# Hybrid attention layer: forgetting attention, retention, memory attention, gated output projections

A Trainium2 kernel in Tile, and a series of changes to it. Each change is traced through the code, then its result is given.

`projection` works through the tokens in three thirds: `a_parts` or `a_sums` writes seven high and low operand pairs into the `ho` tiles, and the weight groups multiply them in up to seven parts, `p0` to `p6`, in the groups traced here with one unit per pair of token tiles and one for the sample tile. TensorE accumulates in PSUM, ScalarE and VectorE evacuate and split values into `F32R` pairs, GpSimd takes a share of the elementwise work, and DMAs carry the results to DRAM scratch tensors. The lists in `todo` weave the preparation of the next operands between these parts, with temporaries from `pw`, whose tags have two slots unless `bufs` says otherwise. Later phases load the scratch tensors for forgetting attention, retention, memory attention and the output projection. Tile derives waits from the tiles' reads and writes and from the slots of each tag.

## The inputs

The reference program's inputs, by name, type and shape:

~~~text
x_prompt: float32 [1, 2048, 1024]
x_sample: float32 [8, 16, 1024]
mem_prompt: float32 [1, 256, 1024]
cache_fox_k: float32 [1, 8, 2048, 8, 64]
cache_fox_v: float32 [1, 8, 2048, 8, 64]
cache_fox_logf: float32 [1, 8, 2048, 8]
state_ret: float32 [1, 8, 4, 128, 256]
cache_mem_k: float32 [1, 8, 256, 4, 128]
cache_mem_v: float32 [1, 8, 256, 4, 128]
g_norm: float32 [1, 1024]
g_mem_norm: float32 [1, 1024]
w_in: float32 [1, 1024, 9224]
b_f: float32 [1, 8]
b_merge: float32 [1, 3072]
g_fox_q: float32 [1, 64]
g_fox_k: float32 [1, 64]
g_mem_q: float32 [1, 128]
g_mem_k: float32 [1, 128]
w_mem_kv: float32 [1, 1024, 1024]
w_p_fox: float32 [1, 512, 1024]
w_p_ret: float32 [1, 1024, 1024]
w_p_mem: float32 [1, 512, 1024]
w_out: float32 [1, 1024, 1024]
~~~

## The kernel

This version passes the check below. Parts that the changes do not touch are left out, as marked.

~~~python
from contextlib import ExitStack
import numpy as np
import concourse.bass as bass
import concourse.tile as tile
from concourse import mybir
from concourse._compat import with_exitstack
F32 = mybir.dt.float32
F32R = mybir.dt.float32r
BF16 = mybir.dt.bfloat16
I32 = mybir.dt.int32
AF = mybir.ActivationFunctionType
ALU = mybir.AluOpType
AX = mybir.AxisListType
PSUM = bass.MemoryType.PSUM
DRAM = bass.MemoryType.DRAM
P = 128
D = 1024
EPS = 1e-6
SEQ = 2048
NB, TS = 8, 16
PAST = 2048
NMEM = 256
C_FQ, C_FK, C_FV, C_FF, C_FG = 0, 512, 1024, 1536, 1544
C_RQ, C_RK, C_RV, C_RG = 2056, 2568, 3080, 4104
C_MQ, C_MG, C_GL = 5128, 5640, 6152
NSLOT = 17
NT = NSLOT * P
SAMPLE = 16
THIRDS = [((0, 1, 2), (3, 4, 5)), ((6, 7, 8), (9, 10, 11)), ((12, 13), (14, 15))]
OUT_W = {2: 256, 3: 512, 4: 512}
OUT_BLOCKS = [(0, 2), (2, 4), (6, 4), (10, 4), (14, 3)]
GAMMA = [1.0 - 2.0 ** (-5.0 - h) for h in range(4)]
K_ID, K_CAU, K_BLK, K_SEL, K_BM = 0, 128, 256, 384, 512
K_DQ, K_KS, K_GP, K_TRI = 520, 528, 536, 544
K_W = 672
def _consts():
# ... lines 37 to 56 left out
    pos = np.concatenate([np.arange(SEQ), np.tile(PAST + np.arange(TS), NB)])
# ... lines 58 to 62 left out
def body(ctx: ExitStack, tc: tile.TileContext, a, o, stop=99):
    nc = tc.nc
    V, S, G, T = nc.vector, nc.scalar, nc.gpsimd, nc.tensor
    S.preload_act_table_set("exp_and_others")
    cp = ctx.enter_context(tc.tile_pool(name="const", bufs=1))
    sp = ctx.enter_context(tc.tile_pool(name="small", bufs=3))
    dr = ctx.enter_context(tc.tile_pool(name="dram", bufs=1, space=DRAM))
    ps = {}
    def psum_pools(stack, **bufs):
        ps.clear()
        for n, k in bufs.items():
            ps[n] = stack.enter_context(tc.tile_pool(name="ps_" + n, bufs=k, space=PSUM))
    def psum_more(stack, side, **bufs):
        for n, k in bufs.items():
            ps[n] = stack.enter_context(tc.tile_pool(name="ps_" + n, bufs=k, space=PSUM, side=side))
    banks = []
    def pmm():
        n = banks.pop(0)
        banks.append(n)
        return ps[n].tile([P, 512], F32, name=n)
    def ptp(dt=F32):
        return ps["tp"].tile([P, 512], dt, name="tp")
    def pss():
        return ps["sc"].tile([P, 512], F32, name="sc")
    def pso():
        return ps["ov"].tile([P, 512], F32, name="ov")
    def pys():
        return ps["ys"].tile([P, 512], F32, name="ys")
    def pdt(dt=F32):
        return ps["tp"].tile([P, 512], dt, name="tp")
    def prm():
        return ps["rm"].tile([P, 512], F32, name="rm")
    def pry():
        return ps["ry"].tile([P, 512], F32, name="ry")
    def pym():
        return ps["ym"].tile([P, 512], F32, name="ym")
    kc = cp.tile([P, K_W], F32, name="kc")
    ident = kc[:, K_ID:K_ID + P]
    identr = cp.tile([P, P], F32R, name="identr")
    identb = cp.tile([P, P], BF16, name="identb")
    selr = cp.tile([P, P], F32R, name="selr")
    maskb = cp.tile([P, P], BF16, name="maskb")
    gq = cp.tile([P, 64], F32, name="gq")
    gk = cp.tile([P, 64], F32, name="gk")
    gmq = cp.tile([P, 128], F32, name="gmq")
    gmk = cp.tile([P, 128], F32, name="gmk")
    bfb = cp.tile([P, 8], F32, name="bfb")
    bm = cp.tile([P, 24], F32, name="bm")
    def constants():
# ... lines 112 to 122 left out
        bmr = cp.tile([24, P], F32, name="bmr")
# ... lines 124 to 127 left out
    qtH = dr.tile([512, NT], F32R, name="qtH")
    qtL = dr.tile([512, NT], F32R, name="qtL")
    ktH = dr.tile([512, NT], F32R, name="ktH")
    ktL = dr.tile([512, NT], F32R, name="ktL")
    vhl = dr.tile([NT, 8, P], F32R, name="vhl")
    crq = dr.tile([8, 4, SEQ], F32R, name="crq")
    crk = dr.tile([8, 4, SEQ], F32R, name="crk")
    fgd = dr.tile([512, NT], F32, name="fgd")
    mgd = dr.tile([512, NT], F32, name="mgd")
    rqd = dr.tile([NT, 512], F32, name="rqd")
    rkd = dr.tile([NT, 512], F32, name="rkd")
    rvd = dr.tile([NT, 1024], F32, name="rvd")
    rgd = dr.tile([NT, 1024], F32, name="rgd")
    gtd = dr.tile([3072, NT], F32, name="gtd")
    ind = dr.tile([2048, NT], F32, name="ind")
    lfd = dr.tile([P, 8], F32, name="lfd")
    mqH = dr.tile([512, NT], F32R, name="mqH")
    mqL = dr.tile([512, NT], F32R, name="mqL")
    mkH = dr.tile([512, NMEM], F32R, name="mkH")
    mkL = dr.tile([512, NMEM], F32R, name="mkL")
    mvd = dr.tile([NMEM, 512], F32, name="mvd")
    zf = cp.tile([P, NSLOT, 8], F32, name="zf")
    lfs = cp.tile([P, 8], F32, name="lfs")
    def f32(t):
        return t.bitcast(F32)
    def dma(out, in_):
        nc.sync.dma_start(out, in_)
    def rsqrt(ms, n, scale):
        v = sp.tile([P, 16], F32, name="rs_v")[:, :n]
        y = sp.tile([P, 16], F32, name="rs_y")[:, :n]
        t = sp.tile([P, 16], F32, name="rs_t")[:, :n]
        V.tensor_scalar(v, ms, scale, EPS, ALU.mult, ALU.add)
        V.tensor_scalar(y.bitcast(I32), v.bitcast(I32), -0.5, 1597463007.0, ALU.mult, ALU.add)
        for _ in range(3):
            V.tensor_tensor(t, y, y, ALU.mult)
            V.scalar_tensor_tensor(t, t, -0.5, v, ALU.mult, ALU.mult)
            V.scalar_tensor_tensor(y, t, 1.5, y, ALU.add, ALU.mult)
        return y
    def split(h, l, src, eng=None):
        if eng is None:
            S.copy(h, src)
        else:
            eng.tensor_copy(h, src)
        V.tensor_tensor(l, src, f32(h), ALU.subtract)
    def wload_plain(wp, src, chunks, cols, eng=None):
        wh = wp.tile([P, 2048], F32R, name="wh")
        wl = wp.tile([P, 2048], F32R, name="wl")
# ... lines 175 to 179 left out
        for i in range(2):
            raw = wp.tile([P, 1024], F32, name="wraw")
# ... lines 182 to 186 left out
    def mm3(out, lh, ll, rh, rl, first, last):
        T.matmul(out, lh, rh, start=first, stop=False)
        T.matmul(out, lh, rl, start=False, stop=False)
        T.matmul(out, ll, rh, start=False, stop=last)
    A11, A12, A22, S1, S2, S3, S4 = range(7)
    B11, B21, B22, T1, T2, T3, T4 = range(7)
    BLOCKS = {B11: (0, 0), B21: (1, 0), B22: (1, 1)}
    WR, WO, RAW = 5, 5, 4
    def projection(hp, wp, pw):
        ho = [[hp.tile([P, 4, 384], F32R, name=f"ho{k}{i}") for i in range(2)] for k in range(7)]
        def norm(srcs, gt, start=None):
            n = len(srcs)
            ms = sp.tile([P, 2], F32, name="n_ms")
            xs = [pw.tile([P, D], F32, name="x") for _ in srcs]
# ... lines 201 to 204 left out
            for i, x in enumerate(xs):
                z = pw.tile([P, D], BF16, name="hll")
# ... lines 207 to 217 left out
        def put(k, cs, src, eng=None):
            h, l = ho[k][0][:, :, cs], ho[k][1][:, :, cs]
            S.copy(h, src)
            (eng or V).tensor_tensor(l, src, f32(h), ALU.subtract)
        def a_sums(p11, p21, p12, p22, cs, w):
            def tmp(nm):
                return pw.tile([P, 512], F32, name=nm).rearrange("p (c t) -> p c t", c=4)[:, :, :w]
# ... lines 225 to 242 left out
        def scaled(tag, srcs, r, j, gt):
            xs = [pw.tile([P, D], F32, name=tag) for _ in srcs]
            for i, (x, src) in enumerate(zip(xs, srcs)):
                dma(x, src)
                V.scalar_tensor_tensor(x, x, r[:, j + i:j + i + 1], gt, ALU.mult, ALU.mult)
            return xs
        def a_parts(x1, x2, cs):
            def tmp(nm):
                return pw.tile([P, 512], F32, name=nm).rearrange("p (c t) -> p c t", c=4)
            b = xT(x1, 0)
            a11 = tmp("hlh")
            S.copy(a11, b)
            put(A11, cs, b)
            yield
            put(A12, cs, xT(x1, 1))
            yield
            b = xT(x2, 0)
            a21 = tmp("hll")
            S.copy(a21, b)
            b = xT(x2, 1)
            s1 = tmp("hlh")
            V.tensor_tensor(s1, b, a21, ALU.add)
            s2 = tmp("hll")
            G.tensor_tensor(s2, s1, a11, ALU.subtract)
            put(S2, cs, s2)
            yield
            put(S1, cs, s1)
            G.tensor_tensor(a21, a11, a21, ALU.subtract)
            yield
            put(S3, cs, a21)
            yield
            V.tensor_tensor(s1, xT(x1, 1), s2, ALU.subtract)
            put(S4, cs, s1)
            yield
            put(A22, cs, xT(x2, 1))
            yield
        def norm_pair(src1, src2, gt, i, start=None):
            x1, x2 = norm([src1, src2], gt, start)
            a_sums(lambda: xT(x1, 0), lambda: xT(x2, 0), lambda: xT(x1, 1), lambda: xT(x2, 1), slice(i * P, (i + 1) * P), P)
        def sample_parts(x):
            xs = pw.tile([P, 1024], F32, name="x").rearrange("p (k c t) -> p k c t", k=2, c=4)
            v = [xs[:, 0], xs[:, 1]]
            for half in range(2):
                S.copy(v[half], xT(x, half))
            a_sums(lambda: v[0][:, :, :64], lambda: v[0][:, :, 64:], lambda: v[1][:, :, :64], lambda: v[1][:, :, 64:],
                   slice(256, 320), 64)
            put(A11, slice(320, 384), v[0][:, :, 64:])
            put(A12, slice(320, 384), v[1][:, :, 64:])
# ... lines 291 to 304 left out
        def mem_product(src, c0, done):
            d = pw.tile([P, 1040], F32, name="raw", bufs=RAW)[:, :1024].rearrange("p (t n) -> p t n", t=2)
            cs = slice(0, P)
            for nh in range(2):
                banks_ = [bank("a", 256), bank("b", 256)]
                for dh in range(2):
                    w = plain(src, c0, dh, nh)
                    for r, ka in enumerate(((A11, A12), (M21, A22))):
                        k = ka[dh]
                        prod(banks_[r], lambda c: ho[k][0][:, c, cs], lambda c: ho[k][1][:, c, cs],
                             lambda c: w[0][:, c], lambda c: w[1][:, c], dh == 0, dh == 1)
                S.copy(d[:, 0, nh * 256:(nh + 1) * 256], banks_[0])
                V.tensor_copy(d[:, 1, nh * 256:(nh + 1) * 256], banks_[1])
            done(d)
        def wraw(w):
            return wp.tile([P, 4, 260], F32, name="wr", bufs=WR)[:, :, :w]
        def wblock(src, c0, w, dh, nh):
            t = wraw(w)
            dma(t, src[dh * 512:(dh + 1) * 512, c0 + nh * w:c0 + (nh + 1) * w].rearrange("(c p) n -> p c n", p=P))
            return t
        def wsplit(t, w, eng):
            h = wp.tile([P, 4, 260], F32R, name="wh", bufs=WO)[:, :, :w]
            l = wp.tile([P, 4, 260], F32R, name="wl", bufs=WO)[:, :, :w]
# ... lines 328 to 334 left out
            def raw():
                return wraw(w)
            def block(dh, nh):
                return wblock(src, c0, w, dh, nh)
            def put_w(t, eng):
                return wsplit(t, w, eng)
# ... lines 341 to 351 left out
            def total(k, out, x, y, op):
                G.tensor_tensor(out, x, y, op)
                if sums:
                    dma(sums[k], out)
                return out
# ... lines 357 to 367 left out
        def bank(n, w):
            return ps[n].tile([P, 512], F32, name=n)[:, :w]
        def prod(out, lh, ll, rh, rl, first, last):
            for c in range(4):
                T.matmul(out, lh(c), rh(c), start=first and c == 0, stop=False, skip_group_check=True)
                T.matmul(out, lh(c), rl(c), start=False, stop=False, skip_group_check=True)
                T.matmul(out, ll(c), rh(c), start=False, stop=last and c == 3, skip_group_check=True)
        def unit(mm, w, sink):
            t = {}
            def keep(nm):
                t[nm] = pw.tile([P, 384], F32, name="kp", bufs=6)[:, :w]
                S.copy(t[nm], t["a"])
            def p0():
                t["a"] = bank("a", w)
                mm(t["a"], A11, 0, True, False)
                keep("c1")
            def p1():
                b = bank("b", w)
                mm(b, A12, 1, True, True)
                sink(0, 0, b, t["c1"])
            def p2():
                mm(t["a"], S2, 2, False, False)
                keep("u2")
            def p3():
                t["c"] = bank("b", w)
                mm(t["c"], S1, 3, True, False)
            def p4():
                mm(t["a"], S3, 4, False, False)
                keep("u3")
                sink(1, 1, t["c"], t["u3"])
            def p5():
                mm(t["c"], S4, 5, False, True)
                sink(0, 1, t["c"], t["u2"])
            def p6():
                mm(t["a"], A22, 6, False, True)
                sink(1, 0, t["a"], None)
            return [p0, p1, p2, p3, p4, p5, p6]
        def natural(i, ops, w, done):
            t = {}
            cs = slice(i * P, (i + 1) * P)
            def mm(out, ka, k, first, last):
                prod(out, lambda c: ho[ka][0][:, c, cs], lambda c: ho[ka][1][:, c, cs],
                     lambda c: ops[k][0][:, c], lambda c: ops[k][1][:, c], first, last)
            def sink(r, n, in0, in1):
                if "raw" not in t:
                    t["raw"] = pw.tile([P, 1040], F32, name="raw", bufs=RAW)[:, :4 * w].rearrange("p (t n) -> p t n", t=2)
# ... lines 414 to 419 left out
        def natural_sample(ops, w, done):
            t = {}
            cs = slice(256, 384)
            def mm(out, ka, k, first, last):
                prod(out, lambda c: ho[ka][0][:, c, cs], lambda c: ho[ka][1][:, c, cs],
                     lambda c: ops[k][0][:, c], lambda c: ops[k][1][:, c], first, last)
            def p0():
                t["a"] = bank("a", w)
                mm(t["a"], A11, 0, True, False)
                t["c1"] = pw.tile([P, 384], F32, name="kp", bufs=6)[:, :w]
                S.copy(t["c1"], t["a"])
            def p1():
                b = bank("b", w)
                mm(b, A12, 1, True, True)
                t["raw"] = pw.tile([P, 1040], F32, name="raw", bufs=RAW)
                V.tensor_tensor(t["raw"][:, :w], b, t["c1"], ALU.add)
            def p3():
                mm(t["a"], A11, 3, False, False)
            def p5():
                mm(t["a"], A12, 5, False, True)
                S.copy(t["raw"][:, w:2 * w], t["a"])
            return [p0, p1, None, p3, None, p5, None], lambda: done(t["raw"][:, :2 * w].unsqueeze(1))
        def rows(dst, ts, w, c0=0):
            v = dst[:, c0:c0 + w].rearrange("(s p) c -> p s c", p=P)
            return v[:, ts[0]:ts[0] + 1] if len(ts) == 1 else v[:, ts[0]:ts[1] + 1:ts[1] - ts[0]]
        def out_rows(name, ts, w):
            if ts[0] == SAMPLE:
                return o[name + "_s"].unsqueeze(1)
            return rows(o[name + "_p"], ts, w)
        def headnorm(raw, n, nh, dh, gt):
            flat = raw[:, :n * 512]
            sq = pw.tile([P, 1024], F32, name="x")
            S.activation(sq[:, :n * 512], flat, AF.Square)
            k = n * nh
            ms = sp.tile([P, 16], F32, name="hn_ms")[:, :k]
# ... lines 455 to 459 left out
        def store_T(raw, n, ts, dH, dL):
            for i in range(n):
# ... lines 462 to 464 left out
                h = pw.tile([P, 512], F32R, name="hlh")
                l = pw.tile([P, 512], F32R, name="hll")
# ... lines 467 to 472 left out
        def put_off(g):
            later.append((clock[0] + 3, g))
        def n512(raw, n):
            return raw.rearrange("p t n -> p (t n)")
        def do_qk(which, gt, dH, dL):
            def f(raw, n, ts):
                headnorm(n512(raw, n), n, 8, 64, gt)
                if which == "k":
                    dma(out_rows("fk", ts, 512), raw)
                put_off(lambda: store_T(raw, n, ts, dH, dL))
            return f
        def do_mq(raw, n, ts):
            headnorm(n512(raw, n), n, 4, 128, gmq)
            put_off(lambda: store_T(raw, n, ts, mqH, mqL))
        def do_v(raw, n, ts):
            dma(out_rows("fv", ts, 512), raw[:, :, :512])
            for i in range(n):
                vt = pw.tile([P, 1024], F32R, name="x").rearrange("p (h d) -> p h d", h=8)
# ... lines 491 to 495 left out
        def do_rope(which, dst):
            def f(raw, n, ts):
# ... lines 498 to 502 left out
                rt = pw.tile([P, 2, 192], F32, name="hll")[:, :n]
                dma(rt, rows(a["rope"], ts, 192))
                rb = pw.tile([P, 1024], F32, name="x")[:, :n * 512]
# ... lines 506 to 515 left out
        def do_rv(gi):
            def f(raw, n, ts):
                dma(rows(rvd, ts, 512, gi * 512), raw)
            return f
        def do_rg(gi):
            def f(raw, n, ts):
                flat = n512(raw, n)
                t = pw.tile([P, 1024], F32, name="x")[:, :n * 512]
# ... lines 524 to 527 left out
        def tgroup(ops, third, evac):
            N = 320 if len(third[0]) == 2 else 384
# ... lines 530 to 532 left out
                def mm(out, ka, k, first, last, fs=fs):
                    prod(out, lambda c: ops[k][0][:, c, fs], lambda c: ops[k][1][:, c, fs],
                         lambda c: ho[ka][0][:, c, :N], lambda c: ho[ka][1][:, c, :N], first, last)
# ... lines 536 to 545 left out
        def gz(w):
            if not half:
                t = pw.tile([P, D], F32, name="gz")
                half.extend((t[:, 512:], t[:, :512]))
            return half.pop()[:, :w]
# ... lines 551 to 573 left out
        gn = pw.tile([P, D], F32, name="gn", bufs=1)
        def do_mk(raw, n, ts):
            headnorm(n512(raw, n), n, 4, 128, gmk)
            dma(rows(o["mk_p"], ts, 512), raw)
            put_off(lambda: store_T(raw, n, ts, mkH, mkL))
        def do_mv(raw, n, ts):
            dma(rows(o["mv_p"], ts, 512), raw)
            dma(rows(mvd, ts, 512), raw)
# ... lines 582 to 592 left out
        def start():
            dma(ident, a["consts"][:, :P])
            dma(gn, a["g_norm"].partition_broadcast(P))
        def tokens(t):
            return a["x_sample"] if t == SAMPLE else a["x_prompt"][t * P:(t + 1) * P]
        def prep(i, pair):
            norm_pair(*[tokens(t) for t in pair], gn, i, start if 0 in pair else None)
        def fn_of(fn, n, ts):
            return lambda raw: fn(raw, n, ts)
        nexts = []
        for third in THIRDS[1:]:
            nexts.append([tokens(t) for pair in zip(*third) for t in pair] + ([tokens(SAMPLE)] if len(third[0]) == 2 else []))
        nexts.append([a["mem_prompt"][:P], a["mem_prompt"][P:]])
        roots = [pw.tile([P, 8], F32, name="nx_r", bufs=1), pw.tile([P, 8], F32, name="nx_s", bufs=1)]
        msq = pw.tile([P, 8], F32, name="nx_ms", bufs=1)
        def stats(ti, gi):
            srcs = nexts[ti]
            if 1 <= gi <= len(srcs):
                x = pw.tile([P, D], F32, name="x")
                dma(x, srcs[gi - 1])
                z = pw.tile([P, D], BF16, name="hll")
                S.activation(z, x, AF.Square, accum_out=msq[:, gi - 1:gi])
            elif gi == len(srcs) + 2:
                n = len(srcs)
                V.tensor_copy(roots[ti % 2][:, :n], rsqrt(msq[:, :n], n, 1.0 / D))
        groups = []
        kept = {g: {k: dr.tile([P, 4, 260 if g == "fv" else 256], F32, name=f"sum_{g}{k}") for k in (T1, T2, T3, T4)} for g in order}
        for ti, third in enumerate(THIRDS):
            tp = list(zip(*third))
            for gi, g in enumerate(order):
                w = 260 if g == "fv" else 256
                sums = kept[g]
                if g in fm:
                    c0, ev = fm[g]
                    groups.append((win, c0, w, sums, ti == 0, lambda ops, third=third, ev=ev: tgroup(ops, third, ev), ti, gi))
                    continue
                c0, fn = nat[g]
                def make(ops, tp=tp, fn=fn, w=w, third=third):
                    u = [natural(i, ops, w, fn_of(fn, 2, ts)) for i, ts in enumerate(tp)]
                    if len(third[0]) == 2:
                        u.append(natural_sample(ops, w, fn_of(fn, 1, (SAMPLE,))))
                    return u
                groups.append((win, c0, w, sums, ti == 0, make, ti, gi))
        ready = []
        mem = [(gi, nh, dh) for gi in range(2) for nh in range(2) for dh in range(2)]
        def supply():
            for src, c0, w, sums, first, *_ in groups:
                for p in operands(src, c0, w, sums, first):
                    ready.append(p)
                    yield
            for gi, nh, dh in mem:
                ready.append(wsplit(wblock(a["w_mem_kv"], gi * 512, 256, dh, nh), 256, V))
                yield
        feed = supply()
        used = [0]
        def take():
            while len(ready) < used[0] + WO:
                if next(feed, StopIteration) is StopIteration:
                    break
            used[0] += 1
            return ready[used[0] - 1]
        def plain(src, c0, dh, nh):
            return take()
        def tick():
            clock[0] += 1
            if later and later[0][0] <= clock[0]:
                later.pop(0)[1]()
        last = len(order) - 1
        lag = (0, 1, 3)
        for make, ti, gi in [g[5:] for g in groups]:
            ops = [None] * 7
            units = make(ops)
            nu = len(units)
            todo = {}
            if gi == 0 and ti == 0:
                steps = [(d - i, i) for d in range(7 + nu - 1) for i in range(nu) if 0 <= d - i < 7]
                for i, pair in enumerate(zip(*THIRDS[0])):
                    todo.setdefault(steps.index((0, i)), []).append(lambda i=i, pair=pair: prep(i, pair))
            elif gi == 0:
                steps = [(d - lag[i], i) for d in range(7 + lag[nu - 1]) for i in reversed(range(nu)) if 0 <= d - lag[i] < 7]
                third, r = THIRDS[ti], roots[(ti - 1) % 2]
                pairs = list(zip(*third))
                def at(i, ahead, k, fn):
                    todo.setdefault(max(0, steps.index((k, i)) - ahead), []).append(fn)
                for n in (0, 0, 1, 1, 2):
                    todo.setdefault(n, []).append(lambda g=second: next(g))
                if nu == 3 and len(pairs) == 3:
                    third_ = {}
                    def begin(pairs=pairs, r=r):
                        third_["g"] = a_parts(*scaled("x", [tokens(t) for t in pairs[2]], r, 4, gn), slice(256, 384))
                    todo.setdefault(0, []).append(begin)
                    for k in range(7):
                        at(2, 2, k, lambda: next(third_["g"]))
                else:
                    def begin(r=r):
                        third_x.extend(scaled("x", [tokens(SAMPLE)], r, 4, gn))
                    third_x = []
                    todo.setdefault(0, []).append(begin)
                    at(2, 2, 0, lambda: sample_parts(third_x[0]))
            else:
                steps = [(k, i) for k in range(7) for i in range(nu)]
            if gi == last:
                r = roots[ti % 2]
                if ti < 2:
                    pairs = list(zip(*THIRDS[ti + 1]))
                    src = [[tokens(t) for t in p] for p in pairs]
                    nx = {}
                    def begin(src=src, r=r):
                        nx[0] = a_parts(*scaled("x", src[0], r, 0, gn), slice(0, P))
                        nx[1] = scaled("gz", src[1], r, 2, gn)
                    def begin1():
                        nx[2] = a_parts(*nx[1], slice(P, 2 * P))
                        next(nx[2])
                        next(nx[2])
                    todo.setdefault(0, []).append(begin)
                    for k in range(7):
                        todo.setdefault(steps.index((k, 0)) + 1, []).append(lambda: next(nx[0]))
                    todo.setdefault(steps.index((6, 1)) + 1, []).append(begin1)
                else:
                    nx = {}
                    def begin(r=r):
                        gm = pw.tile([P, D], F32, name="gn", bufs=1)
                        dma(gm, a["g_mem_norm"].partition_broadcast(P))
                        nx[0] = mem_parts(*scaled("x", nexts[2], r, 0, gm))
                    todo.setdefault(0, []).append(begin)
                    for k in range(7):
                        todo.setdefault(steps.index((k, 0)) + 1, []).append(lambda: next(nx[0]))
            seen = 0
            for n, (k, i) in enumerate(steps):
                for fn in todo.get(n, ()):
                    fn()
                    if gi == 0 and ti == 0 and n == 0:
                        next(feed)
                        constants()
                if ops[k] is None:
                    ops[k] = take()
                if n == 1:
                    stats(ti, gi)
                run_ = units[i][0][k]
                if run_:
                    run_()
                if i == nu - 1:
                    tick()
                if k == 6 and units[i][1]:
                    units[i][1]()
            if gi == last and ti < 2:
                second = nx[2]
# ... lines 740 to 746 left out
    with tc.tile_pool(name="hp", bufs=1) as hp, tc.tile_pool(name="w", bufs=2) as wp, tc.tile_pool(name="pw", bufs=2) as pw:
        projection(hp, wp, pw)
    stage.close()
    def forget(fp):
        w = NSLOT * 8
        zz = zf.rearrange("p s h -> p (s h)")
        def st(nm):
            return fp.tile([P, NSLOT * 8], F32, name=nm)
        e, u, wv, w2, q = st("ls_e"), st("ls_u"), st("ls_w"), st("ls_w2"), st("ls_q")
        V.scalar_tensor_tensor(u, zz, -1.0, zz, ALU.mult, ALU.max)
        S.activation(e, u, AF.Exp, scale=-1.0)
        V.tensor_scalar(u, e, 2.0, None, ALU.add)
        V.reciprocal(u, u)
# ... lines 760 to 765 left out
        lf = fp.tile([P, NSLOT, 8], F32, name="lf")
# ... lines 767 to 772 left out
        def row(nm, dt=F32):
            return fp.tile([8, SEQ], dt, name=nm)
# ... lines 775 to 798 left out
        yield
    def wave(units, skew=1):
        live, units, step = [], list(units), 0
        while live or units:
            if units and step % skew == 0:
                live.append(units.pop(0))
            step += 1
            for u in list(live):
                try:
                    next(u)
                except StopIteration:
                    live.remove(u)
            yield
    def paced(g, n, total):
        for _ in g:
            yield total / n
    def weave(*streams):
        live = [[g, 0.0, n] for g, n in streams]
        while live:
            s = min(live, key=lambda v: v[1] / v[2])
            try:
                s[1] += next(s[0]) or 1
            except StopIteration:
                live.remove(s)
            yield
    def ret_load(rw, t):
        rows = slice(t * P, (t + 1) * P)
        q = rw.tile([P, 512], F32, name="rq", bufs=1)
        k = rw.tile([P, 512], F32, name="rk", bufs=1)
        v = rw.tile([P, 1024], F32, name="rv", bufs=1)
        g = rw.tile([P, 1024], F32, name="rg")
# ... lines 830 to 834 left out
    def ret_parts(rw, q, k, v):
        qt = rw.tile([P, 512], F32, name="qt")
        kt = rw.tile([P, 512], F32, name="kt")
        qh = rw.tile([P, 512], F32R, name="qh")
        ql = rw.tile([P, 512], F32R, name="ql")
# ... lines 840 to 846 left out
        knh = rw.tile([P, 512], F32R, name="knh")
        knl = rw.tile([P, 512], F32R, name="knl")
        S.copy(knh, k)
        G.tensor_tensor(knl, k, f32(knh), ALU.subtract)
        vh = rw.tile([P, 1024], F32R, name="vh")
        vl = rw.tile([P, 1024], F32R, name="vl")
# ... lines 853 to 855 left out
    def ret_scores(rw, qt, kt, mask, nm="sm"):
# ... lines 857 to 860 left out
        sm = rw.tile([P, 512], F32, name=nm, bufs=1)
        V.tensor_tensor(sm, sc, mask, ALU.mult)
        smh = rw.tile([P, 512], F32R, name="smh")
        sml = rw.tile([P, 512], F32R, name="sml")
# ... lines 865 to 867 left out
    def ret_norm(rw, ob, g, dq, nm="y"):
        bs = rw.tile([P, 4, 6], F32, name="bs")
        mv = rw.tile([P, 4, 2], F32, name="mv")
# ... lines 871 to 873 left out
        v2 = rw.tile([P, 4], F32, name="gv")
        V.tensor_tensor(v2, mv[:, :, 1], dq, ALU.mult)
        V.tensor_tensor(v2, v2, dq, ALU.mult)
        r = rsqrt(v2, 4, 1.0)
        sa = rw.tile([P, 4], F32, name="gsa")
        V.tensor_tensor(sa, r, dq, ALU.mult)
        y = rw.tile([P, 1024], F32, name=nm)
        for h in range(4):
            hc = slice(h * 256, (h + 1) * 256)
            G.tensor_scalar(g[:, hc], g[:, hc], sa[:, h:h + 1], 0.5, ALU.mult, ALU.mult)
            V.scalar_tensor_tensor(y[:, hc], ob[:, h], mv[:, h, 0:1], g[:, hc], ALU.subtract, ALU.mult)
        return y
    def ret_store(rw, y, t):
        for k2 in range(2):
# ... lines 888 to 891 left out
            yt = rw.tile([P, 4, P], F32, name="yt")
            S.copy(yt, p.rearrange("p (c t) -> p c t", t=P))
            dma(ind[512 + k2 * 512:512 + (k2 + 1) * 512, t * P:(t + 1) * P].rearrange("(c p) t -> p c t", p=P), yt)
    def retention(rp, rw):
        cur = [None, None, None]
        mask = rp.tile([P, 512], F32, name="rmask")
        def unit(t):
# ... lines 899 to 906 left out
            ob = rw.tile([P, 4, 256], F32, name="ob")
# ... lines 908 to 917 left out
            sn = rw.tile([P, 4, 256], F32, name="st")
# ... lines 919 to 934 left out
            else:
                snh = rw.tile([P, 4, 256], F32R, name="sth")
                snl = rw.tile([P, 4, 256], F32R, name="stl")
# ... lines 938 to 943 left out
        def sample():
            q, k, v, g = ret_load(rw, SAMPLE)
            qt, kt, qh, ql, knh, knl, vh, vl = ret_parts(rw, q, k, v)
            mask = rp.tile([P, 512], F32, name="rmask")
# ... lines 948 to 951 left out
            zs = [rw.tile([P, 2, 2, P], F32R, name="qt"), rw.tile([P, 2, 2, P], F32R, name="sm", bufs=1)]
# ... lines 953 to 955 left out
            ob = rw.tile([P, 4, 256], F32, name="ob")
            for h2 in range(2):
# ... lines 958 to 968 left out
                for b in range(NB):
                    bs = slice(b * TS, (b + 1) * TS)
                    s0 = rw.tile([P, 2, 256], F32, name="st")
                    dma(s0, a["state_ret"][b][hs].rearrange("h k v -> k h v"))
                    s0h = rw.tile([P, 2, 256], F32R, name="sth")
                    s0l = rw.tile([P, 2, 256], F32R, name="stl")
# ... lines 975 to 981 left out
                    zk = rw.tile([P, 2, 256], F32R, name="kt")
# ... lines 983 to 992 left out
                    sn = rw.tile([P, 2, 256], F32, name="y")
# ... lines 994 to 1009 left out
    def softmax_scale(nmx, l, f, nq, ncx, name):
# ... lines 1011 to 1013 left out
        nm = sp.tile([P, 2], F32, name=name + "nm")[:, :nq]
# ... lines 1015 to 1023 left out
    def load_q(pool, bufs, h, b):
        r = slice(h * 64, (h + 1) * 64)
        cols = slice(b * 256, (b + 1) * 256)
        qa = pool.tile([P, 256], F32R, name="qa", bufs=bufs)
        qb = pool.tile([68, 256], F32R, name="qb", bufs=bufs)
# ... lines 1029 to 1033 left out
    def load_k(pool, h, c):
        r = slice(h * 64, (h + 1) * 64)
        cs = slice(c * 512, (c + 1) * 512)
        ka = pool.tile([P, 512], F32R, name="ka")
        kb = pool.tile([68, 512], F32R, name="kb")
        vv = pool.tile([P, 4, P], F32R, name="vv")
# ... lines 1040 to 1045 left out
    def fox(f0, fp, fw):
        kvs = {}
        nk, nq = [1], [0]
        def scores(h, b, st):
# ... lines 1050 to 1064 left out
            nmx = sp.tile([P, 2, 4], F32, name="f_mx")[:, :, :ncx]
            l = sp.tile([P, 2, 4], F32, name="f_l")[:, :, :ncx]
            f = sp.tile([P, 2, 4], F32, name="f_f")[:, :, :ncx]
            pts, parts = [[], []], []
            for ci in range(ncx):
                for j in range(2):
# ... lines 1071 to 1079 left out
                    pt = fw.tile([P, 512], F32, name="pt", bufs=14)
                    pts[j] += [pt[:, i * P:(i + 1) * P] for i in range(w // P)]
                    parts.append((pt[:, :w], f[:, j, ci:ci + 1]))
                    V.tensor_reduce(nmx[:, j, ci:ci + 1], sc[:, :w], AX.X, ALU.max, negate=True)
                    S.activation(pt[:, :w], sc[:, :w], AF.Exp, bias=nmx[:, j, ci:ci + 1], accum_out=l[:, j, ci:ci + 1])
                    yield
            softmax_scale(nmx, l, f, 2, ncx, "f_")
            for pt, fb in parts:
                G.tensor_scalar(pt, pt, fb, 0.5, ALU.mult, ALU.mult)
            st += [pts, kv]
        def values(h, b, st):
# ... lines 1091 to 1094 left out
            fg = fw.tile([P, 256], F32, name="fg")
            dma(fg[base:base + 64], fgd[r, cols])
            ov = pso()
            def prep(k2):
                p = ptp()
                pv = p.rearrange("p (k t) -> p k t", k=2)
                ph = fw.tile([P, 2, 256], F32R, name="ph", bufs=5)
                pl = fw.tile([P, 2, 256], F32R, name="pl", bufs=5)
# ... lines 1103 to 1126 left out
            ot = fw.tile([P, 256], F32, name="f_ot")
# ... lines 1128 to 1133 left out
        units = [(h, b) for h in range(4) for b in range(8)] + [(h, 0) for h in range(4, 8)] + [(h, b) for h in range(4, 8) for b in range(1, 8)]
        prev = None
        for h, b in units:
            st = []
            gens = [(scores(h, b, st), 2 * len(chunks((2 * b + 2) * P)) + 1)]
            if prev is not None:
                gens.append((values(*prev), prev[1] + 2.5))
            yield from weave(*gens)
            if prev is not None:
# ... lines 1143 to 1145 left out
    def decode_fox(dp, dw):
        sc0 = slice(SEQ, SEQ + P)
        sl0 = slice(SAMPLE * P, (SAMPLE + 1) * P)
        qs = [dp.tile([P, 4, P], F32R, name=f"dq{i}") for i in range(2)]
        ks = [dp.tile([P, 4, P], F32R, name=f"dk{i}") for i in range(2)]
        for t, d in zip(qs + ks, (qtH, qtL, ktH, ktL)):
            dma(f32(t), f32(d)[:, sc0].rearrange("(g p) t -> p g t", p=P))
        fg = dp.tile([P, 4, P], F32, name="dfg")
        dma(fg, fgd[:, sl0].rearrange("(g p) t -> p g t", p=P))
        oT = dp.tile([P, 4, P], F32, name="doT")
        lc = dp.tile([P, NB, 16, 8], F32, name="lc")
# ... lines 1157 to 1159 left out
        tot = dp.tile([P, NB, 8], F32, name="ctot")
        V.tensor_copy(tot, lc[:, :, 0])
        tp = dp.tile([P, P], F32, name="sufm")
# ... lines 1163 to 1167 left out
        suf = dp.tile([P, NB, 8], F32, name="csuf")
# ... lines 1169 to 1171 left out
        cn = dp.tile([P, 8], F32, name="cn")
        V.tensor_scalar(cn, p[:, :8], -1.0, None, ALU.mult)
        cnr = dp.tile([P, 2, 8], F32R, name="cnr")
# ... lines 1175 to 1178 left out
        cnT = dp.tile([16, P], F32R, name="cnT")
        V.tensor_copy(cnT, f32(p)[:16, :P])
        ln = dp.tile([16, NB, 8], F32, name="ln")
        dma(ln, lfd.rearrange("(b t) h -> t b h", t=TS))
        cqp = pdt()
        for b in range(NB):
            lq = dw.tile([16, 8, 16], F32, name="lq", bufs=1)
# ... lines 1186 to 1188 left out
        cq = dp.tile([P, NB], F32, name="cq")
        V.tensor_copy(cq, cqp[:, :NB])
        qblk = []
        for i in range(2):
            pair = [dp.tile([P, 4, 160], F32R, name=f"qb{i}{k}") for k in range(2)]
            for z in pair:
                V.memset(f32(z), 0.0)
            qblk.append(pair)
        def unit(b):
            qb = []
            for src, dst in zip(qs, qblk[b % 2]):
                for hf in range(2):
                    rr = slice(64 * hf, 64 * hf + 64)
                    G.tensor_copy(dst[rr, :, hf * TS:(hf + 1) * TS], f32(src)[rr, :, b * TS:(b + 1) * TS])
                qb.append(dst.rearrange("p g c -> p (g c)")[:, :512].rearrange("p (g c) -> p g c", g=4))
            cs = dw.tile([P, 16, 8], F32, name="cs")
            V.tensor_tensor(cs[:, 0:15], lc[:, b, 1:16], suf[:, b].unsqueeze(1).broadcast_to([P, 15, 8]), ALU.add)
            V.tensor_copy(cs[:, 15], suf[:, b])
            cb = dw.tile([P, 16, 16], F32R, name="cb")
            V.tensor_copy(cb[:, :, 0:8], cs)
            V.tensor_tensor(cb[:, :, 8:16], cs, f32(cb)[:, :, 0:8], ALU.subtract)
            pts = [dw.tile([P, 512], F32, name="dpt", bufs=6) for _ in range(4)] + [dw.tile([P, 16], F32, name="dptn")]
            nmx = sp.tile([P, 1, 5], F32, name="d_mx")
            l = sp.tile([P, 1, 5], F32, name="d_l")
            f = sp.tile([P, 1, 5], F32, name="d_f")
            kv = a["cache_fox_k"][b].rearrange("(p j) c -> p j c", p=P)
            vvw = a["cache_fox_v"][b].rearrange("(p j) c -> p j c", p=P)
            crow = dw.tile([P, 512], F32R, name="crow")
# ... lines 1217 to 1221 left out
            for ci in range(5):
                sc = pys()
                if ci < 4:
                    w = 512
                    kts = []
                    for j in range(2):
                        kt = dw.tile([P, 2, 512], F32, name="dkt", bufs=3)
                        dma(kt, kv[:, 4 * ci + 2 * j:4 * ci + 2 * j + 2])
                        kts += [kt[:, 0], kt[:, 1]]
                    for g4 in range(4):
# ... lines 1232 to 1234 left out
                        kh = dw.tile([P, 512], F32R, name="dkh", bufs=3)
                        kl = dw.tile([P, 512], F32R, name="dkl", bufs=3)
# ... lines 1237 to 1248 left out
                bia = sp.tile([P, 1], F32, name="d_b")
# ... lines 1250 to 1258 left out
            for ci in range(5):
# ... lines 1260 to 1262 left out
                pr = dw.tile([P, 4, 2, 2, 64], F32R, name="dpr", bufs=1)
# ... lines 1264 to 1267 left out
                if ci < 4:
                    for j in range(4):
                        if j % 2 == 0:
                            vt = dw.tile([P, 2, 512], F32, name="dvt")
                            dma(vt, vvw[:, 4 * ci + j:4 * ci + j + 2])
                            vh = dw.tile([P, 2, 512], F32R, name="dvh")
                            vl = dw.tile([P, 2, 512], F32R, name="dvl")
# ... lines 1275 to 1282 left out
                else:
                    vn = dw.tile([16, 8, P], F32R, name="dvn", bufs=1)
# ... lines 1285 to 1290 left out
                    os = dw.tile([P, 512], F32, name="dos", bufs=1)
# ... lines 1292 to 1304 left out
    def mem_prompt(dp, dw):
        mkT = [dp.tile([P, 4, NMEM], F32R, name=f"mkT{i}") for i in range(2)]
        mvN = [dp.tile([P, 2, 512], F32R, name=f"mvN{i}") for i in range(2)]
        for t, d in zip(mkT, (mkH, mkL)):
            dma(f32(t), f32(d).rearrange("(h p) m -> p h m", p=P))
        mvf = dp.tile([P, 2, 512], F32, name="mvf")
        dma(mvf, mvd.rearrange("(m p) c -> p m c", p=P))
        split(mvN[0], mvN[1], mvf)
        def unit(b, h):
            cols = slice(b * 256, (b + 1) * 256)
            r = slice(h * P, (h + 1) * P)
            hv = dw.tile([P, 256], F32R, name="mqh", bufs=3)
            lv = dw.tile([P, 256], F32R, name="mql", bufs=3)
            dma(f32(hv), f32(mqH)[r, cols])
            dma(f32(lv), f32(mqL)[r, cols])
            mg = dw.tile([P, 256], F32, name="mgt", bufs=4)
            dma(mg, mgd[r, cols])
            sc = pys()
            sv = sc.rearrange("p (s m) -> p s m", s=2)
            for i in range(2):
                ts = slice(i * P, (i + 1) * P)
                mm3(sv[:, i], hv[:, ts], lv[:, ts], mkT[0][:, h], mkT[1][:, h], True, True)
            mx = sp.tile([P, 2], F32, name="m_mx")
            V.tensor_reduce(mx, sv, AX.X, ALU.max, negate=True)
            V.tensor_scalar(mx, mx, 128.0 ** -0.5, None, ALU.mult)
            pt = dw.tile([P, 2, 256], F32, name="m_pt", bufs=3)
            l = sp.tile([P, 2], F32, name="m_l")
            for i in range(2):
                S.activation(pt[:, i], sv[:, i], AF.Exp, scale=128.0 ** -0.5, bias=mx[:, i:i + 1], accum_out=l[:, i:i + 1])
            V.reciprocal(l, l)
            for i in range(2):
                G.tensor_scalar(pt[:, i], pt[:, i], l[:, i:i + 1], 0.5, ALU.mult, ALU.mult)
            yield
            p = ptp()
            tv2 = p.rearrange("p (m t) -> p m t", m=2)
            for m in range(2):
                for i in range(2):
                    T.transpose(tv2[:, m, i * P:(i + 1) * P], pt[:, i, m * P:(m + 1) * P], ident)
            ph = dw.tile([P, 2, 256], F32R, name="m_ph", bufs=3)
            pl = dw.tile([P, 2, 256], F32R, name="m_pl", bufs=3)
# ... lines 1345 to 1349 left out
            ot = dw.tile([P, 256], F32, name="m_ot", bufs=3)
# ... lines 1351 to 1353 left out
    def decode_mem(dp, dw):
        sl0 = slice(SAMPLE * P, (SAMPLE + 1) * P)
        mg = dp.tile([P, 4, P], F32, name="mmg")
        dma(mg, mgd[:, sl0].rearrange("(g p) t -> p g t", p=P))
        oT = dp.tile([P, 4, P], F32, name="moT")
        qms = [dp.tile([P, 4, P], F32R, name=f"qms{i}") for i in range(2)]
        for t, d in zip(qms, (mqH, mqL)):
            dma(f32(t), f32(d)[:, sl0].rearrange("(h p) t -> p h t", p=P))
        qblk = [[dp.tile([P, 4, 80], F32R, name=f"mq{i}{k}") for k in range(2)] for i in range(2)]
# ... lines 1363 to 1366 left out
        def unit(b):
            bs = slice(b * TS, (b + 1) * TS)
            kt = dw.tile([P, 2, 512], F32, name="mkt")
            vt = dw.tile([P, 2, 512], F32, name="mvt")
# ... lines 1371 to 1373 left out
            for src, zp in zip(qms, qblk):
                z = zp[b % 2]
                G.tensor_copy(z[:, :, 0:TS], f32(src)[:, :, bs])
                qb.append(z.rearrange("p h c -> p (h c)")[:, :256].rearrange("p (h c) -> p h c", h=4))
            parts = []
            for h2 in range(2):
# ... lines 1380 to 1384 left out
                kh = dw.tile([P, 512], F32R, name="mkh", bufs=3)
                kl = dw.tile([P, 512], F32R, name="mkl", bufs=3)
                split(kh, kl, p)
                parts.append((kh, kl))
            vh = dw.tile([P, 2, 512], F32R, name="mvh")
            vl = dw.tile([P, 2, 512], F32R, name="mvl")
# ... lines 1391 to 1398 left out
            mx = sp.tile([64, 1], F32, name="dm_mx")
            l = sp.tile([64, 1], F32, name="dm_l")
            V.tensor_reduce(mx, sc[:64, :256], AX.X, ALU.max, negate=True)
            V.tensor_scalar(mx, mx, 128.0 ** -0.5, None, ALU.mult)
            pt = dw.tile([64, 256], F32, name="mpt")
# ... lines 1404 to 1410 left out
            pr = dw.tile([P, 2, 2, 64], F32R, name="mpr")
# ... lines 1412 to 1418 left out
            os = dw.tile([P, 512], F32, name="mos")
# ... lines 1420 to 1428 left out
    sumid = cp.tile([P, 64], F32, name="sumid")
    V.tensor_tensor(sumid, ident[:, :64], ident[:, 64:], ALU.add)
    dmf = cp.tile([P, 16], F32, name="dmf")
    dmask = cp.tile([P, 16], BF16, name="dmask")
    dma(dmf, a["dmask"])
    V.tensor_copy(dmask, dmf)
    def run(g):
        for _ in g:
            pass
    def pools(stack, side, *names):
        return [stack.enter_context(tc.tile_pool(name=n, bufs=k, side=side)) for n, k in names]
    def out_block(b, n, wp, ip, op, ow, weng):
        m = n * P
        cols = slice(b * P, b * P + m)
        ih = ip.tile([P, 16, OUT_W[n]], F32R, name="ih")
        il = ip.tile([P, 16, OUT_W[n]], F32R, name="il")
        for c4 in range(8):
            raw = ip.tile([P, 2, OUT_W[n]], F32, name="iraw", bufs=2)
            dma(raw[:, :, :m], ind[c4 * 256:(c4 + 1) * 256, cols].rearrange("(c p) t -> p c t", p=P))
            split(ih[:, 2 * c4:2 * c4 + 2, :m], il[:, 2 * c4:2 * c4 + 2, :m], raw[:, :, :m])
        mh = op.tile([P, 8, OUT_W[n]], F32R, name="mh")
        ml = op.tile([P, 8, OUT_W[n]], F32R, name="ml")
        for dc in range(8):
            wH, wL = wload_plain(wp, a["w_p"][dc], 16, P, weng)
            gt = ow.tile([P, 3, OUT_W[n]], F32, name="gt")
            dma(gt[:, :, :m], gtd.rearrange("(i c p) t -> c p i t", i=3, p=P)[dc][:, :, cols])
            ts = []
            for i, (c0, c1) in enumerate(((0, 4), (4, 12), (12, 16))):
# ... lines 1457 to 1459 left out
                t = ow.tile([P, OUT_W[n]], F32, name=f"gm{i}")
# ... lines 1461 to 1467 left out
        for gi in range(4):
            wH, wL = wload_plain(wp, a["w_out"][:, gi * 256:(gi + 1) * 256], 8, 256, weng)
            cc = slice(gi * 256, (gi + 1) * 256)
            for i in range(n):
# ... lines 1472 to 1476 left out
                x = ow.tile([P, 256], F32, name="x")
# ... lines 1478 to 1527 left out
_OUTS = [("y_p", (SEQ, D)), ("y_s", (P, D)), ("fk_p", (SEQ, 512)), ("fv_p", (SEQ, 512)), ("logf_p", (SEQ, 8)),
         ("ret_state_p", (4, 128, 256)), ("mk_p", (NMEM, 512)), ("mv_p", (NMEM, 512)), ("fk_s", (P, 512)), ("fv_s", (P, 512)),
         ("logf_s", (P, 8)), ("ret_state_s", (NB, 4, 128, 256))]
_SHAPES = [(1, SEQ, D), (NB, TS, D), (1, 1, SEQ, 8, 64), (1, 1, SEQ, 8, 64), (1, 1, SEQ, 8), (1, 1, 4, 128, 256),
# ... lines 1532 to 1549 left out
def _build(arrays):
    import concourse.bacc as bacc
    nc = bacc.Bacc("TRN2", target_bir_lowering=False, num_devices=1)
    a = {n: nc.dram_tensor("in_" + n, v.shape, mybir.dt.from_np(v.dtype), kind="ExternalInput").ap() for n, v in arrays.items()}
    o = {n: nc.dram_tensor("out_" + n, s, F32, kind="ExternalOutput").ap() for n, s in _OUTS}
# ... lines 1555 to 1564 left out
~~~

## The check

Each version is built for the chip and then run in the instruction-level simulator with its race detector on. The run must end, and the outputs must be finite and agree with the reference within bounds. A version can fail by a data race (a PSUM bank conflict among them), a semaphore race, a deadlock, NaN or inf, wrong values, a read of memory that it has not written, or a refusal by the build. The simulator fills memory that was never written with NaN and refuses most reads of bytes that still belong to an earlier tile. Tile gives a tile its slot at its first write; tiles of one tag take their slots in the order in which the code first writes them, while other ready work may be reordered; a deadlock over slots is found when the kernel is built.

## Change 1, to the kernel above

This one passes the check and is taken as given; a later change starts from it.

~~~diff
--- before.py
+++ after.py
@@ -674,8 +674,8 @@
                 pairs = list(zip(*third))
                 def at(i, ahead, k, fn):
                     todo.setdefault(max(0, steps.index((k, i)) - ahead), []).append(fn)
-                for n in (0, 0, 1, 1, 2):
-                    todo.setdefault(n, []).append(lambda g=second: next(g))
+                for k in range(2, 7):
+                    at(1, 3, k, lambda g=second: next(g))
                 if nu == 3 and len(pairs) == 3:
                     third_ = {}
                     def begin(pairs=pairs, r=r):
~~~

## Change 2, on top of change 1

~~~diff
--- before.py
+++ after.py
@@ -659,6 +659,8 @@
                 later.pop(0)[1]()
         last = len(order) - 1
         lag = (0, 1, 3)
+        gm = None
+        first_parts = None
         for make, ti, gi in [g[5:] for g in groups]:
             ops = [None] * 7
             units = make(ops)
@@ -682,13 +684,13 @@
                         third_["g"] = a_parts(*scaled("x", [tokens(t) for t in pairs[2]], r, 4, gn), slice(256, 384))
                     todo.setdefault(0, []).append(begin)
                     for k in range(7):
-                        at(2, 2, k, lambda: next(third_["g"]))
+                        at(2, 4, k, lambda: next(third_["g"]))
                 else:
                     def begin(r=r):
                         third_x.extend(scaled("x", [tokens(SAMPLE)], r, 4, gn))
                     third_x = []
                     todo.setdefault(0, []).append(begin)
-                    at(2, 2, 0, lambda: sample_parts(third_x[0]))
+                    at(2, 3, 0, lambda: sample_parts(third_x[0]))
             else:
                 steps = [(k, i) for k in range(7) for i in range(nu)]
             if gi == last:
@@ -702,7 +704,6 @@
                         nx[1] = scaled("gz", src[1], r, 2, gn)
                     def begin1():
                         nx[2] = a_parts(*nx[1], slice(P, 2 * P))
-                        next(nx[2])
                         next(nx[2])
                     todo.setdefault(0, []).append(begin)
                     for k in range(7):
@@ -736,6 +737,7 @@
                 if k == 6 and units[i][1]:
                     units[i][1]()
             if gi == last and ti < 2:
+                next(nx[2])
                 second = nx[2]
         for gi, fn in enumerate((do_mk, do_mv)):
             mem_product(a["w_mem_kv"], gi * 512, fn_of(fn, 2, (0, 1)))
~~~

The third pair's parts and the sample's parts are prepared earlier, one advance of `nx[2]` moves from `begin1` to the group's end, and two unused names are set. Two things are to be checked: whether `s1` of `second` can get an `hlh` slot after `third_["g"]` has taken its `a11`, and whether the seven advances of `nx[2]` write every `ho` operand before unit 1 reads it.

Unit 2's part 0 is step 5 of the group, so `at(2, 4, k, ...)` puts the first advance of `third_["g"]` at step 1. Its `a11` takes one of the two `hlh` slots of `pw`; the `a11` of `second` has held the other since `begin1`. `second` first writes `s1` in its third advance, at step 3, where `at(1, 3, k, ...)` stands.

`V.tensor_tensor(s1, b, a21, ALU.add)` therefore finds both slots held. The `a11` of `second` must still be read by `G.tensor_tensor(s2, s1, a11, ALU.subtract)`, which needs `s1`. The other `a11` must be read by the same line of `third_["g"]`, which needs that generator's own `s1`, a tile of the tag that comes after this one. Neither slot is released, and the circle is closed.

The seven advances do stand in order: `A11` in `begin1`, `A12` at the group's end, the rest at steps 3, 6, 9, 12 and 15 for parts at 6 to 18. But `S2` is made from `s2`, so unit 1 stops before `p2` and the build cannot finish.

Verdict: it deadlocks.

Result: the version deadlocked.

~~~text
DeadlockException: Deadlock detected!
Tile gn_17973 (needed by I-17974, InstDMACopy from kernel.py::154) is waiting for a slot of tag 'gn' (without tag= or offset=, a tile's tag is its name) of pool 'pw' (bufs=1); all of that tag's slots are held by gn_130.
Tile x_6994 (needed by I-6995, InstDMACopy from kernel.py::154) is waiting for a slot of tag 'x' (without tag= or offset=, a tile's tag is its name) of pool 'pw' (bufs=2); all of that tag's slots are held by x_6536, x_6537.
Tile hlh_6620 (needed by I-6621, InstTensorTensor from kernel.py::264) is waiting for a slot of tag 'hlh' (without tag= or offset=, a tile's tag is its name) of pool 'pw' (bufs=2); all of that tag's slots are held by hlh_6511, hlh_6568.
[cut]
~~~

## Change 3, to the kernel above

~~~diff
--- before.py
+++ after.py
@@ -1131,7 +1131,7 @@
             V.tensor_tensor(ot[bs], ov[bs, :256], ot[bs], ALU.add)
             V.tensor_tensor(ot[bs], ot[bs], fg[bs], ALU.mult)
             dma(ind[r, cols], ot[bs])
-        units = [(h, b) for h in range(4) for b in range(8)] + [(h, 0) for h in range(4, 8)] + [(h, b) for h in range(4, 8) for b in range(1, 8)]
+        units = [(h, b) for h in range(8) for b in range(8)]
         prev = None
         for h, b in units:
             st = []
@@ -1326,11 +1326,10 @@
                 mm3(sv[:, i], hv[:, ts], lv[:, ts], mkT[0][:, h], mkT[1][:, h], True, True)
             mx = sp.tile([P, 2], F32, name="m_mx")
             V.tensor_reduce(mx, sv, AX.X, ALU.max, negate=True)
-            V.tensor_scalar(mx, mx, 128.0 ** -0.5, None, ALU.mult)
             pt = dw.tile([P, 2, 256], F32, name="m_pt", bufs=3)
             l = sp.tile([P, 2], F32, name="m_l")
             for i in range(2):
-                S.activation(pt[:, i], sv[:, i], AF.Exp, scale=128.0 ** -0.5, bias=mx[:, i:i + 1], accum_out=l[:, i:i + 1])
+                S.activation(pt[:, i], sv[:, i], AF.Exp, bias=mx[:, i:i + 1], accum_out=l[:, i:i + 1])
             V.reciprocal(l, l)
             for i in range(2):
                 G.tensor_scalar(pt[:, i], pt[:, i], l[:, i:i + 1], 0.5, ALU.mult, ALU.mult)
~~~

The units of `fox` now run head by head, and `mem_prompt` no longer applies the factor `128.0 ** -0.5` to `mx` or in the `AF.Exp` activation. Two things are to be checked: whether `scores` finds its own head's `ka`, `kb` and `vv` in `kvs` under the new order, and whether the logits in `sv` already carry the scale the reference softmax applies.

The earlier list already runs heads 0 to 3 head by head, with `b` from 0 to 7, and the new list walks heads 4 to 7 the same way. `load_k` picks its rows by `r = slice(h * 64, (h + 1) * 64)` from the head it is given, and `values(*prev)` gets the `h`, `b` and `st` that `scores` has just finished. The order does not decide this change.

In `mem_prompt`, `mm3` writes plain products of `mqH`/`mqL` and `mkH`/`mkL` into `sv`. The kernel before the diff passes with the factor applied once, as `scale` on `sv` and on `mx` to match; `decode_mem` keeps its factor for the same `mqH` and `mqL`. The diff touches none of the code that makes these operands, so `sv` carries no scale of its own.

The Trainium skill's page "ScalarE: Activation LUTs" gives an ACTIVATE as `func(scale * in + bias)`. Without `scale` the exponent is 128 ** 0.5, about 11.3, times too large. Subtracting the maximum keeps it finite and `l` still normalises, but the weights are far too sharp, so the prompt's output is wrong.

Verdict: it gives wrong values.

Result: the version gave wrong values.

~~~text
output 0 (1, 2048, 1024): relative error 1.317e-01 (under 2e-2 is asked for); farthest at (0, 87, 387): 1.8194756507873535 for -0.19079095125198364
output 1 (8, 16, 1024): relative error 4.893e-06 (under 2e-2 is asked for); farthest at (3, 15, 1010): -0.16208408772945404 for -0.16202697157859802
output 2 (1, 1, 2048, 8, 64): relative error 4.851e-07 (under 2e-2 is asked for); farthest at (0, 0, 736, 2, 11): 13.919074058532715 for 13.919044494628906
output 3 (1, 1, 2048, 8, 64): relative error 5.217e-07 (under 2e-2 is asked for); farthest at (0, 0, 2023, 5, 2): 2.2237801551818848 for 2.2237837314605713
output 4 (1, 1, 2048, 8): relative error 2.954e-06 (under 2e-2 is asked for); farthest at (0, 0, 1876, 6): -0.9751511812210083 for -0.9751561284065247
[cut]
~~~

## Change 4, to the kernel above

~~~diff
--- before.py
+++ after.py
@@ -659,6 +659,8 @@
                 later.pop(0)[1]()
         last = len(order) - 1
         lag = (0, 1, 3)
+        gm = None
+        first_parts = None
         for make, ti, gi in [g[5:] for g in groups]:
             ops = [None] * 7
             units = make(ops)
@@ -682,13 +684,13 @@
                         third_["g"] = a_parts(*scaled("x", [tokens(t) for t in pairs[2]], r, 4, gn), slice(256, 384))
                     todo.setdefault(0, []).append(begin)
                     for k in range(7):
-                        at(2, 2, k, lambda: next(third_["g"]))
+                        at(2, 4, k, lambda: next(third_["g"]))
                 else:
                     def begin(r=r):
                         third_x.extend(scaled("x", [tokens(SAMPLE)], r, 4, gn))
                     third_x = []
                     todo.setdefault(0, []).append(begin)
-                    at(2, 2, 0, lambda: sample_parts(third_x[0]))
+                    at(2, 3, 0, lambda: sample_parts(third_x[0]))
             else:
                 steps = [(k, i) for k in range(7) for i in range(nu)]
             if gi == last:
@@ -702,7 +704,6 @@
                         nx[1] = scaled("gz", src[1], r, 2, gn)
                     def begin1():
                         nx[2] = a_parts(*nx[1], slice(P, 2 * P))
-                        next(nx[2])
                         next(nx[2])
                     todo.setdefault(0, []).append(begin)
                     for k in range(7):
@@ -736,6 +737,7 @@
                 if k == 6 and units[i][1]:
                     units[i][1]()
             if gi == last and ti < 2:
+                next(nx[2])
                 second = nx[2]
         for gi, fn in enumerate((do_mk, do_mv)):
             mem_product(a["w_mem_kv"], gi * 512, fn_of(fn, 2, (0, 1)))
~~~

The third pair's parts and the sample's parts are prepared earlier, one advance of `nx[2]` moves from `begin1` to after the group's last step, and two unused names are set. Two things are to be checked: whether the `hlh` and `hll` tiles of `second` are released without needing later work of `third_["g"]` or `sample_parts`, and whether `ho[A12]` for unit 1 is complete before its `p1`.

The loop `for n in (0, 0, 1, 1, 2)` still places advances 3 to 7 of `second`, two at step 0, two at step 1, one at step 2, and it appends them before any other entry of those steps. Unit 2's part 0 is step 5, so `third_["g"]` starts at step 1 and `sample_parts` runs at step 2. Advance 3 writes the last of the four temporaries, `s2`; advance 4 reads `a11` last, advance 5 `a21`, advance 6 `s1` and `s2`. All of that is coded before the first `hlh` write of `third_["g"]` or `sample_parts`, so every release depends on earlier code alone, and two slots per tag serve both users.

`begin1` makes advance 1, which puts `A11`, and `next(nx[2])` after the last step makes advance 2, which puts `A12`. Both precede the next third's first group, where unit 1's `p0` is step 1 and `p1` is step 3. Tile orders those matmuls after the writes by the `ho` tiles. `third_["g"]` writes columns 256 to 383, which units 0 and 1 do not read, at steps 1, 4, 7, 10, 13, 15 and 16, ahead of unit 2's parts.

Verdict: it passes the check.

Result: the version passed the check.

## Change 5, on top of change 4

~~~diff
--- before.py
+++ after.py
@@ -676,8 +676,8 @@
                 pairs = list(zip(*third))
                 def at(i, ahead, k, fn):
                     todo.setdefault(max(0, steps.index((k, i)) - ahead), []).append(fn)
-                for n in (0, 0, 1, 1, 2):
-                    todo.setdefault(n, []).append(lambda g=second: next(g))
+                for k in range(2, 7):
+                    at(1, 3, k, lambda g=second: next(g))
                 if nu == 3 and len(pairs) == 3:
                     third_ = {}
                     def begin(pairs=pairs, r=r):
@@ -737,7 +737,6 @@
                 if k == 6 and units[i][1]:
                     units[i][1]()
             if gi == last and ti < 2:
-                next(nx[2])
                 second = nx[2]
         for gi, fn in enumerate((do_mk, do_mv)):
             mem_product(a["w_mem_kv"], gi * 512, fn_of(fn, 2, (0, 1)))
~~~

The advances of `second` move to three steps ahead of unit 1's parts 2 to 6, and the advance of `nx[2]` at the group's end is removed. Two things are to be checked: whether the remaining advances carry `a_parts` through its `put` of `A22` before unit 1's `p6`, and whether `s1` of `second` can get an `hlh` slot beside its own `a11` and that of `third_["g"]`.

`a_parts` yields after `A11`, `A12`, `S2`, `S1`, `S3`, `S4` and `A22`, so it needs seven advances. `begin1` makes one, and `range(2, 7)` makes five, at steps 3, 6, 9, 12 and 15. The sixth stops after `put(S4, cs, s1)`. Unit 1's `p6`, at step 18, would read columns 128 to 255 of `ho[A22]` as the previous third left them. That is a fault of values; it would need a run to appear, and slots are settled while the kernel is built.

`third_["g"]` makes its first advance four steps ahead of step 5, at step 1, and its `a11` takes an `hlh` slot. The `a11` of `second` has the other, and `pw` gives the tag two. `second` now reaches `V.tensor_tensor(s1, b, a21, ALU.add)` in its third advance, at step 6, and no slot is free. Its own `a11` is still wanted by `G.tensor_tensor(s2, s1, a11, ALU.subtract)`, after `s1`. The `a11` of `third_["g"]` is wanted by the same line there, whose `s1`, coded at step 7, stands behind this one. Nothing can release.

Verdict: it deadlocks.

Result: the version deadlocked.

~~~text
DeadlockException: Deadlock detected!
Tile gn_17959 (needed by I-17960, InstDMACopy from kernel.py::154) is waiting for a slot of tag 'gn' (without tag= or offset=, a tile's tag is its name) of pool 'pw' (bufs=1); all of that tag's slots are held by gn_130.
Tile x_6987 (needed by I-6988, InstDMACopy from kernel.py::154) is waiting for a slot of tag 'x' (without tag= or offset=, a tile's tag is its name) of pool 'pw' (bufs=2); all of that tag's slots are held by x_6529, x_6530.
Tile hlh_6677 (needed by I-6678, InstTensorTensor from kernel.py::264) is waiting for a slot of tag 'hlh' (without tag= or offset=, a tile's tag is its name) of pool 'pw' (bufs=2); all of that tag's slots are held by hlh_6511, hlh_6561.
[cut]
~~~
